# A change to a kernel

A Trainium2 kernel in raw Bass. Each change is traced through the code before it is run; then its result is given, and at the end why.

## The inputs

From the reference program:

~~~python
D_MODEL = 1024
BATCH = 1
SEQ = 256
DEPTH = 2
HEAD_DIM = 64
H_SB = 4
H_DSA = 4
H_IDX = 4
D_IDX = 64
TOPK_MAX = 256
H_SW = 8
KV_SW = 2
WINDOW = 128
BLOCK = 128
N_BRANCH = 3
N_BUCKETS = 32
MAX_DISTANCE = 128
N_MEM = 256
H_X = 4
XHEAD_DIM = 128
D_FF_DENSE = (11 * D_MODEL) // 4
N_EXPERTS = 8
TOP_K_EXPERTS = 2
D_FF_EXPERT = (7 * D_MODEL) // 2
N_DENSE_LAYERS = (DEPTH + 1) // 2
N_MOE_LAYERS = DEPTH // 2
EPS = 1e-6
IN_SIZES = (
    H_SB * HEAD_DIM, H_SB * HEAD_DIM, H_SB * HEAD_DIM,
    H_DSA * HEAD_DIM, HEAD_DIM, HEAD_DIM,
    H_IDX * D_IDX, D_IDX, H_IDX,
    H_SW * HEAD_DIM, KV_SW * HEAD_DIM, KV_SW * HEAD_DIM,
    N_BRANCH * D_MODEL,
)
N_IN = sum(IN_SIZES)
kernel_name = 'hybrid_gated_sb_dsa_swa_moe'
_drawn_inputs = setup_inputs
def setup_inputs(seed: int = 0) -> dict:
    key = jax.random.key(seed)
    ks = iter(jax.random.split(key, 32))
    D = D_MODEL
    def nrm(shape, scale):
        return jax.random.normal(next(ks), shape, jnp.float32) * scale
    def gain(shape):
        return 1.0 + nrm(shape, 0.02)
    w_a = H_SB * HEAD_DIM
    w_b = H_DSA * HEAD_DIM
    w_c = H_SW * HEAD_DIM
    w_x = H_X * XHEAD_DIM
    return {
        'x': nrm((BATCH, SEQ, D), 1.0),
        'mem': nrm((BATCH, N_MEM, D), 1.0),
        'rel_bias': nrm((N_BUCKETS, H_DSA + H_SW), 0.2),
        'norm_mix': gain((DEPTH, D)),
        'w_in': nrm((DEPTH, D, N_IN), D ** -0.5),
        'b_gate': nrm((DEPTH, N_BRANCH, D), 0.02),
        'qn_dsa': gain((DEPTH, HEAD_DIM)),
        'kn_dsa': gain((DEPTH, HEAD_DIM)),
        'qn_swa': gain((DEPTH, HEAD_DIM)),
        'kn_swa': gain((DEPTH, HEAD_DIM)),
        'sinks': nrm((DEPTH, H_SW), 0.5),
        'w_pa': nrm((DEPTH, w_a, D), w_a ** -0.5),
        'w_pb': nrm((DEPTH, w_b, D), w_b ** -0.5),
        'w_pc': nrm((DEPTH, w_c, D), w_c ** -0.5),
        'w_out': nrm((DEPTH, D, D), D ** -0.5),
        'norm_x': gain((DEPTH, D)),
        'norm_mem': gain((DEPTH, D)),
        'w_xq': nrm((DEPTH, D, w_x), D ** -0.5),
        'w_xkv': nrm((DEPTH, D, 2 * w_x), D ** -0.5),
        'w_xo': nrm((DEPTH, w_x, D), w_x ** -0.5),
        'qn_x': gain((DEPTH, XHEAD_DIM)),
        'kn_x': gain((DEPTH, XHEAD_DIM)),
        'norm_ffn': gain((DEPTH, D)),
        'w_gu_dense': nrm((N_DENSE_LAYERS, D, 2 * D_FF_DENSE), D ** -0.5),
        'w_down_dense': nrm((N_DENSE_LAYERS, D_FF_DENSE, D), D_FF_DENSE ** -0.5),
        'w_router': nrm((N_MOE_LAYERS, D, N_EXPERTS), D ** -0.5),
        'w_gu_moe': nrm((N_MOE_LAYERS, N_EXPERTS, D, 2 * D_FF_EXPERT), D ** -0.5),
        'w_down_moe': nrm((N_MOE_LAYERS, N_EXPERTS, D_FF_EXPERT, D), D_FF_EXPERT ** -0.5),
    }
def setup_inputs(seed=0):
    import zlib
    import numpy as np
    out = dict(_drawn_inputs(seed))
    spreads = {}
    factors = {'b_gate': 2.764,
     'qn_dsa': 3.494,
     'kn_dsa': 2.748,
     'qn_swa': 8.0,
     'kn_swa': 8.0,
     'sinks': 16.479,
     'norm_x': 2.776,
     'qn_x': 3.154,
     'kn_x': 8.0}
    for name, (base, spread) in spreads.items():
        noise = np.random.default_rng([zlib.crc32(name.encode()), seed]).standard_normal(out[name].shape)
        drawn = base * np.exp(spread * noise) if base else spread * noise
        out[name] = __import__('jax').numpy.asarray(drawn.astype(out[name].dtype))
    for name, factor in factors.items():
        out[name] = (out[name] * factor).astype(out[name].dtype)
    return out
~~~

## The kernel

This version passes the check below. Parts that the changes do not touch are left out, as marked.

~~~python
import math
from contextlib import ExitStack
import concourse.bass as bass
from concourse import mybir
F32 = mybir.dt.float32
F32R = mybir.dt.float32r
I32 = mybir.dt.int32
U32 = mybir.dt.uint32
ALU = mybir.AluOpType
ACT = mybir.ActivationFunctionType
AX = mybir.AxisListType
P = 128
# ... lines 13 to 18 left out
RING = 3
FC = 256
NB = 512
# ... lines 22 to 24 left out
COL = dict(qb=0, kb=256, qc=320, kc=832, qa=960, ka=1216, qi=1472, ki=1728, wi=1792, vb=1796, va=1860, vc=2116, g=2244)
# ... lines 26 to 31 left out
def tiles_of(k, n):
    for c0 in range(0, n, NB):
        cols = min(NB, n - c0)
        step = min(8, SLOT // cols, k // P)
        for r0 in range(0, k, step * P):
            yield r0, min(step, (k - r0) // P), c0, cols
def build(nc, t, out):
    L = t["gate_bias"].shape[0]
    S, D = t["x"].shape[1:]
    TT = S // P
    KC = D // P
    F_DENSE = t["dense_tiles"].shape[0] // (3 * P) * FC
    N_EXP = t["w_router"].shape[2]
# ... lines 45 to 47 left out
    assert (S, D, TT, KC) == (256, 1024, 2, 8)
# ... lines 49 to 51 left out
    for l in range(L):
        tiles = t[f"layer{l}_tiles"]
        at_word = 0
        for name, _, _, k, n in LINEARS:
            blocks[name, l] = len(plan)
            for _, kcs, _, cols in tiles_of(k, n):
                words = P * kcs * cols
                plan.append((tiles[at_word:at_word + words].rearrange("(p w) -> p w", p=P), kcs, cols))
                at_word += words
        FFN0[l] = len(plan)
        if l == 0:
            plan.extend([(None, 4, NB)] * (3 * (F_DENSE // FC)))
    order = [(name, -(-n // NB)) for name, _, _, _, n in LINEARS]
    GB0 = G0 // NB
# ... lines 66 to 71 left out
    place = [s % RING for s in range(len(plan))]
    full = [16 * (s // RING + 1) for s in range(len(plan))]
# ... lines 74 to 88 left out
    with ctx:
        def sb(name, shape, dt=F32):
            return ctx.enter_context(nc.sbuf_tensor(name, shape, dt))
        sems = {}
        def sem(name):
            if name not in sems:
                sems[name] = ctx.enter_context(nc.semaphore(name))
            return sems[name]
        raw = sb("raw", [P, RING, SLOT])
        w_hi = sb("w_hi", [P, RING, SLOT], F32R)
        w_lo = sb("w_lo", [P, RING, SLOT], F32R)
        x_sb = sb("x_sb", [P, TT, D])
        z = sb("z", [P, TT, N_IN])
        scratch = sb("scratch", [P, 6144])
        hT_hi = sb("hT_hi", [P, KC, S], F32R)
        hT_lo = sb("hT_lo", [P, KC, S], F32R)
        headsT = sb("headsT", [P, 15, S])
        mem_kv = sb("mem_kv", [P, 2, 1024])
        o_hi = sb("o_hi", [P, KC, S], F32R)
        o_lo = sb("o_lo", [P, KC, S], F32R)
        consts = sb("consts", [P, 6, P])
        gains = sb("gains", [P, 64])
        hgain = sb("hgain", [P, 256])
        sel_add = sb("sel_add", [P, 3 * P])
        sink = sb("sink", [P, 8])
        w_router = sb("w_router", [P, KC, N_EXP])
        st = sb("st", [P, 192])
        n_iter = sb("n_iter", [1, 2], I32)
        idx8 = sb("idx8", [P, TT, 8], U32)
        row_no = sb("row_no", [P, 2 * TT], U32)
        ident, after_tri, ones, before_tri, iota, causal_add = (consts[:, i, :] for i in range(6))
        ps = ctx.enter_context(nc.psum_tensor("ps", [P, 8, NB], F32))
        psf = ps[:, :, :].rearrange("p b n -> p (b n)")
        expert_rows = nc.dram_tensor("rows_of_experts", ((2 * N_EXP + 1) * P, D), F32, kind="Internal").ap()
        sc = scratch[:, :]
        xn = sc[:, 0:2048].rearrange("p (t d) -> p t d", t=TT)
        hTf = sc[:, 2048:4096].rearrange("p (k s) -> p k s", k=KC)
        mem_n = mem_kv
        memT = sc[:, 4096:6144].rearrange("p (k s) -> p k s", k=KC)
# ... lines 128 to 140 left out
        def load_slot(sp, s):
            src, kcs, n = plan[s]
            sp.dma_start(raw[:, place[s], 0:kcs * n], src).then_inc(sem(f"raw_full{place[s]}"), 16)
        def load_ffn(sp, buf, full, tiles, n):
            sp.dma_start(buf, tiles[bass.ds(n * P, P), :]).then_inc(sem(full), 16)
        def sp_dense(sp, s0, tiles, n):
            def load(s, k, c=0):
                sp.wait_ge(sem("lo_done"), c * 3 + (s - RING + 1))
                load_ffn(sp, raw[:, place[s], :], f"raw_full{place[s]}", tiles, c * 3 + k)
            for half in range(2):
                load(s0 + half, half)
            with sp.Fori(1, n) as c:
# ... lines 153 to 157 left out
        def moe_raw(p):
            return z_flat[:, p * SLOT:(p + 1) * SLOT] if p < RING else raw[:, (MOE0 + p - RING) % RING, :]
        def moe_ring(k):
            return (MOE0 + k - 1) % RING
        def sp_moe(sp, tiles):
            def load(p, row):
                load_ffn(sp, moe_raw(p), f"moe_full{p}", tiles, row)
            def chunk(e, u, d, lo):
                for k in range(3):
                    sp.wait_ge(sem("lo_done"), lo + (k - 6))
                    load(3 * d + k, e * MOE + (u * 6 + 3 * d + k))
            sp.wait_ge(sem("merged"), L)
# ... lines 170 to 172 left out
            for k in range(2):
                sp.wait_ge(sem("lo_done"), MOE0 + k + 1)
# ... lines 175 to 177 left out
            with sp.Fori(2, N_MOE // 2) as u:
                for d in range(2):
                    chunk(0, u, d, u * 6 + (MOE0 + 3 * d))
            sp.wait_ge(sem("routed"), 1)
            n_it = sp.value_load(n_iter[0:1, 0:1], min_val=N_EXP, max_val=2 * N_EXP)
            with sp.Fori(1, n_it) as it:
                with sp.Fori(0, N_MOE // 2) as u:
                    for d in range(2):
                        chunk(it % N_EXP, u, d, it * MOE + (u * 6 + (MOE0 + 3 * d)))
# ... lines 187 to 200 stand in the diff
            sp_moe(sp, t["moe_tiles"])
            for n in range(2 * TT):
                h, i = n // TT, n % TT
                sp.wait_ge(sem("x_final"), n + 1)
                sp.dma_start(out[0, i * P:(i + 1) * P, h * NB:(h + 1) * NB], x_sb[:, i, h * NB:(h + 1) * NB]) \
                    .then_inc(sem("stored"), 16)
            sp.wait_ge(sem("stored"), 16 * 2 * TT)
# ... lines 208 to 211 left out
        def load_memory(eng, l):
            eng.dma_start(mem_n[:, :, :], t["mem"][0].rearrange("(t p) d -> p t d", p=P)).then_inc(sem(f"mem{l}_in"), 16)
# ... lines 214 to 223 left out
        def clear_rows(pool, l):
            pool.memset(z[:, 0, 0:D], 0.0).then_inc(sem("z_zero"), 1)
            pool.wait_ge(sem("z_zero"), 1)
            pool.dma_start(expert_rows.rearrange("(b p) d -> p b d", p=P),
                           z[:, 0:1, 0:D].to_broadcast([P, 2 * N_EXP + 1, D])).then_inc(sem("rows_put"), 16)
        def load_rows(pool, block):
            pool.dma_start(xg_sb, expert_rows[bass.ds(block * P, P), :]).then_inc(sem("xg_in"), 16)
        def pool_moe(pool):
# ... lines 232 to 234 left out
            for k in range(2 * TT):
                pool.indirect_dma_start(expert_rows, bass.IndirectOffsetOnAxis(row_no[:, k:k + 1], 0), xn[:, k % TT, :],
                                        None).then_inc(sem("rows_out"), 16)
            pool.wait_ge(sem("rows_out"), 16 * 2 * TT)
            pool.wait_ge(sem("routed"), 1)
            n_it = pool.value_load(n_iter[0:1, 0:1], min_val=N_EXP, max_val=2 * N_EXP)
            with pool.Fori(1, n_it) as m:
                pool.wait_ge(sem("rows_T"), m)
                load_rows(pool, m)
# ... lines 244 to 251 stand in the diff
            pool.wait_ge(sem("g_split"), 1)
            for k in range(2 * TT):
                j, i = k // TT, k % TT
                pool.wait_ge(sem(f"y_back{k}"), 16)
                if j:
                    pool.wait_ge(sem("x_part"), i + 1)
                pool.tensor_scalar(yg[:, k, :], yg[:, k, :], g_other[:, j, i:i + 1], None, ALU.mult)
                pool.drain()
                pool.tensor_tensor(x_sb[:, i, :], x_sb[:, i, :], yg[:, k, :], ALU.add).then_inc(sem("x_part"), 1)
# ... lines 261 to 277 left out
        def pool_program(pool):
# ... lines 279 to 283 left out
            for l in range(L):
                if l:
                    pool.wait_ge(sem("merged"), l)
# ... lines 287 to 297 left out
            pool.wait_ge(sem("merged"), L)
# ... lines 299 to 303 left out
        def act_split(act, ring, width, raw_v, free_v):
            act.wait_ge(sem(f"raw_full{ring}"), raw_v)
            if free_v is not None:
                act.wait_ge(sem("mm_done"), free_v)
            act.activation(w_hi[:, ring, 0:width], raw[:, ring, 0:width], ACT.Copy).then_inc(sem("hi_done"), 1)
# ... lines 309 to 312 left out
        def act_split_to(act, cnt, end):
            while cnt.n < end:
                s = cnt.n
                _, kcs, n = plan[s]
                act_split(act, place[s], kcs * n, full[s], s - RING + 1 if s >= RING else None)
                cnt.n += 1
        def dve_split_to(v, cnt, end):
            while cnt.n < end:
                s = cnt.n
                _, kcs, n = plan[s]
                dve_split(v, place[s], kcs * n, s + 1)
                cnt.n += 1
# ... lines 325 to 328 left out
        def ahead(split_to, eng, cnt, last, limit):
            split_to(eng, cnt, min(last + RING, limit))
        RS_N = {"mix": 2, "mem": 2, "heads": 30, "xk": 8, "x": 2, "xq": 8, "ffn": 2}
        RS_AT = {key: n for n, key in enumerate((name, l) for l in range(L) for name in RS_N if l == 0 or name != "mem")}
        def rs_cols(name):
            return slice(30, 32) if name == "mem" else slice(0, RS_N[name])
        def act_rsqrt(act, name, l):
# ... lines 336 to 339 left out
            act.activation(rstd[:, c], tmp[:, c], ACT.Exp, scale=-0.5).then_inc(sem("rs0"), 1)
# ... lines 341 to 344 left out
        def dve_newton(v, name, l, dst=None):
# ... lines 346 to 353 left out
            return v.tensor_tensor(rstd[:, c] if dst is None else dst, rstd[:, c], tmp[:, c], ALU.mult)
        def dve_sumsq(v, src, i, col):
            v.tensor_tensor_reduce(sc[:, 0:1024], src[:, i, :], src[:, i, :], 1.0, 0.0, ALU.mult, ALU.add,
                                   ss[:, col + i:col + i + 1])
            v.drain()
        def wait_evac(pe, blk, i):
# ... lines 360 to 367 stand in the diff
                for k in ks:
                    for i in range(TT):
                        ins = pe.transpose(psf[:, k * S + i * P:k * S + (i + 1) * P], src[:, i, k * P:(k + 1) * P],
                                           ident)
                ins.then_inc(sem(name + "_T"), 1)
        def halves(nchunk=KC):
            return [(i, slice(i * nchunk // 2, (i + 1) * nchunk // 2)) for i in range(2)]
        psT = psf[:, 0:KC * S].rearrange("p (k s) -> p k s", k=KC)
        GAIN = {"mix": 0, "mem": 1, "x": 2, "ffn": 3}
        def dve_gain(v, name, l, dst=hTf):
            g0 = (GAIN[name] * L + l) * KC
            for i, ks in halves():
                v.wait_ge(sem(name + "_T"), 2 * l + i + 1)
                g = gains[:, g0 + ks.start:g0 + ks.stop].unsqueeze(2)
                v.tensor_tensor(dst[:, ks, :], psT[:, ks, :], bc(g, [P, KC // 2, S]), ALU.mult) \
                    .then_inc(sem(name + "_F"), 1)
        def act_hi(act, name, l, src, ready, nchunk=KC, mm=None, dst=hT_hi):
            for i, ks in halves(nchunk):
                if mm is not None:
                    act.wait_ge(sem("mm_done"), mm)
                act.wait_ge(sem(ready), 2 * l + i + 1)
                act.activation(dst[:, ks, :], src[:, ks, :], ACT.Copy).then_inc(sem(name + "_H"), 1)
        def dve_lo(v, name, l, src, nchunk=KC):
            for i, ks in halves(nchunk):
                v.wait_ge(sem(name + "_H"), 2 * l + i + 1)
                v.tensor_tensor(hT_lo[:, ks, :], src[:, ks, :], hT_hi[:, ks, :].bitcast(F32), ALU.subtract) \
                    .then_inc(sem(name + "_L"), 1)
        def pe_products(pe, acc, hk, wk, start, stop, hi=hT_hi, lo=hT_lo, x_lo=None, w_low=None):
            for j, ((k, cols), (wh, _)) in enumerate(zip(hk, wk)):
                pe.matmul(acc, hi[:, k, cols], wh, start=start and j == 0, stop=False)
            if x_lo is not None:
                pe.wait_ge(sem(x_lo[0]), x_lo[1])
            for (k, cols), (wh, _) in zip(hk, wk):
                pe.matmul(acc, lo[:, k, cols], wh, start=False, stop=False)
            if w_low is not None:
                pe.wait_ge(sem(w_low[0]), w_low[1])
            for j, ((k, cols), (_, wl)) in enumerate(zip(hk, wk)):
                ins = pe.matmul(acc, hi[:, k, cols], wl, start=False, stop=stop and j == len(hk) - 1)
            return ins
        def pe_block_slot(pe, s, k0, first, final, blk, x_lo=None, hi=hT_hi, lo=hT_lo):
# ... lines 408 to 411 left out
            for i in range(TT):
                if first:
                    wait_evac(pe, blk - 1, i)
                cols = slice(i * P, (i + 1) * P)
                ins = pe_products(pe, ps[:, LIN + i, 0:n], [(k0 + k, cols) for k in range(kcs)],
# ... lines 417 to 421 left out
        def pe_linear(pe, name, l, k0=0, h_ready=None, part=None, hi=hT_hi, lo=hT_lo):
            s, nblk, per = slots_of(name, l)
            for n in range(*(part or (0, nblk * per))):
# ... lines 425 to 428 left out
                    x_lo = (h_ready + "_L", 2 * l + h + 1)
                pe_block_slot(pe, s + n, k0 + 4 * h, h == 0, h == per - 1 or plan[s + n][1] == KC, blk0[name, l] + b, x_lo,
                              hi, lo)
        def dve_linear(v, cnt, name, l, take, limit, b0=0, b1=None):
# ... lines 433 to 442 stand in the diff
            def take(b, i):
                dst = z[:, i, b * NB:(b + 1) * NB]
                if b < GB0 - 1:
                    return v.tensor_scalar(dst, ps[:, LIN + i, :], norm_rs[:, i:i + 1], None, ALU.mult)
                return v.scalar_tensor_tensor(dst, ps[:, LIN + i, :], norm_rs[:, i:i + 1], z[:, 1, b * NB:(b + 1) * NB],
# ... lines 448 to 453 left out
        def pe_dense(pe, s0, n):
            def gate_up(c, half, x_lo=None):
                s, ring = c * 3 + (s0 - 1 + half), place[s0 + 2 + half]
                if isinstance(c, int) and c == 0:
                    s, ring = s0 + half, place[s0 + half]
# ... lines 459 to 461 left out
                for i in range(TT):
                    cols = slice(i * P, (i + 1) * P)
                    ins = pe_products(pe, ps[:, 4 + i, :], [(4 * half + k, cols) for k in range(4)],
                                      [(wh[:, k, :], wl[:, k, :]) for k in range(4)], half == 0, half == 1,
                                      x_lo=x_lo if i == 0 else None, w_low=("lo_done", s + 1) if i == 0 else None)
                ins.then_inc(sem("mm_done"), 1)
            def turn(c):
                pe.wait_ge(sem("act_done"), c + 1)
                for i in range(TT):
                    for f in range(2):
                        ins = pe.transpose(ps[:, 6, (f * TT + i) * P:(f * TT + i + 1) * P],
                                           a_sb[:, i, f * P:(f + 1) * P], ident)
                ins.then_inc(sem("aT_turned"), 1)
            def down(c, s, ring, first, last):
# ... lines 476 to 479 left out
                for i in range(TT):
                    for h in range(2):
                        cols = slice(h * NB, (h + 1) * NB)
                        ins = pe_products(pe, ps[:, 2 * i + h, :], [(f, slice(i * P, (i + 1) * P)) for f in range(2)],
                                          [(wh[:, f, cols], wl[:, f, cols]) for f in range(2)], first, last,
# ... lines 485 to 493 left out
            for half in range(2):
                pe.wait_ge(sem("ffn_H"), half + 1)
                gate_up(0, half, x_lo=("ffn_L", half + 1))
# ... lines 497 to 516 left out
        def act_dense(act, s0, n):
            def split(c, base):
                act_split(act, place[base], SLOT, c * 16 + full[base],
                          c * 3 + (base - RING + 1))
# ... lines 521 to 526 left out
            def aT(c):
                act.wait_ge(sem("aT_turned"), c + 1)
                act.activation(aT_hi[:, :, :], psA(TT), ACT.Copy).then_inc(sem("aT_hi"), 1)
# ... lines 530 to 544 left out
        def at(ip, par, per):
            return ip * (2 * per) + par * per
        def col_of(par):
            return slice(par * P, (par + 1) * P)
        def pe_turn_chunk(pe):
            for f in range(2):
                ins = pe.transpose(ps[:, 6, f * P:(f + 1) * P], a_sb[:, 0, f * P:(f + 1) * P], ident)
            ins.then_inc(sem("aT_turned"), 1)
        def pe_moe_down(pe, first, last, lo_v, aT_v, ring=None):
            ring = moe_ring(2) if ring is None else ring
# ... lines 555 to 558 left out
            for h in range(2):
                cols = slice(h * NB, (h + 1) * NB)
                ins = pe_products(pe, ps[:, h, :], [(f, slice(0, P)) for f in range(2)],
                                  [(wh[:, f, cols], wl[:, f, cols]) for f in range(2)], first, last,
# ... lines 563 to 565 left out
        def pe_moe_gate_up(pe, par, k, ring, bank, lo_v, x_lo=None):
# ... lines 567 to 572 left out
        def pe_moe_chunk(pe, ip, par, u, d, x_lo=None):
            off, coff, c = at(ip, par, MOE), at(ip, par, N_MOE), u * 2 + d
            static = isinstance(c, int)
# ... lines 576 to 579 left out
            if static and c == 1 and not first_expert(ip, par):
                pe.wait_ge(sem("y_sb"), at(ip, par, 1))
            pe_moe_down(pe, static and c == 1, static and c == 0, off + (u * 6 + (3 * d + MOE0 + 2)), coff + (c + N_DENSE))
        def first_expert(ip, par):
            return isinstance(ip, int) and 2 * ip + par == 0
        def pe_turn_rows(pe, n):
            pe.wait_ge(sem("xg_in"), n * 16)
            for k in range(KC):
                ins = pe.transpose(psG[:, k, :], xg_sb[:, k * P:(k + 1) * P], ident)
            ins.then_inc(sem("rows_T"), 1)
        def pe_expert(pe, ip, par):
            n = at(ip, par, 1)
            pe.wait_ge(sem("hg_H"), n + 1)
            if first_expert(ip, par):
                for k in range(2):
                    pe_moe_gate_up(pe, par, k, (MOE0 + k) % RING, 4, MOE0 + k + 1, ("hg_L", 1) if k == 0 else None)
            else:
                pe_moe_chunk(pe, ip, par, 0, 0, ("hg_L", n + 1))
            pe_moe_chunk(pe, ip, par, 0, 1)
            pe_moe_chunk(pe, ip, par, 1, 0)
            pe_turn_rows(pe, n + 1)
            pe_moe_chunk(pe, ip, par, 1, 1)
            with pe.Fori(2, N_MOE // 2) as u:
                pe_moe_chunk(pe, ip, par, u, 0)
                pe_moe_chunk(pe, ip, par, u, 1)
        def pe_moe(pe):
            pe.wait_ge(sem("first_hot"), 1)
            pe.wait_ge(sem("xn_rows"), 1)
            for k in range(KC):
                for i in range(TT):
# ... lines 610 to 621 stand in the diff
                for par in range(2):
                    pe_expert(pe, ip, par)
            pe.wait_ge(sem("act_done"), n_pair * (2 * N_MOE) + N_DENSE)
            pe_turn_chunk(pe)
            lo_v, aT_v = n_pair * (2 * MOE) + MOE0, n_pair * (2 * N_MOE) + N_DENSE
# ... lines 627 to 630 left out
            for h in range(2):
                cols = slice(h * NB, (h + 1) * NB)
                pe_products(pe, ps[:, h, :], [(f, slice(0, P)) for f in range(2)],
                            [(wh[:, f, cols], wl[:, f, cols]) for f in range(2)], False, True, hi=aT_hi, lo=aT_lo,
                            x_lo=("aT_split", aT_v) if h == 0 else None, w_low=("lo_done", lo_v) if h == 0 else None) \
                    .then_inc(sem("last_y"), 1)
            pe.wait_ge(sem("last_to_token"), 1)
            for h in range(2):
                pe.wait_ge(sem("last_y_sb"), h + 1)
                for i in range(TT):
                    pe.matmul(ps[:, LAST[h][i], :], last_to_token[:, i * P:(i + 1) * P], y_sb[:, h * NB:(h + 1) * NB],
                              start=True, stop=True).then_inc(sem("spread"), 1)
        def moe_order(split, act_of, aT_of, hook, first, fori):
            def chunk(u, d, between=None):
# ... lines 645 to 647 left out
                if between is not None:
# ... lines 649 to 663 left out
        def act_moe_split(act, p, ring, full_v, free_v):
            act.wait_ge(sem(f"moe_full{p}"), full_v)
            act.wait_ge(sem("mm_done"), free_v)
            act.activation(w_hi[:, ring, :], moe_raw(p), ACT.Copy).then_inc(sem("hi_done"), 1)
# ... lines 668 to 670 left out
        def act_aT(act, n):
            act.wait_ge(sem("aT_turned"), n)
            act.activation(aT_hi[:, :, 0:P], psA(1), ACT.Copy).then_inc(sem("aT_hi"), 1)
        def act_rows_hi(act, n, par):
            act.wait_ge(sem("rows_T"), n)
            act.activation(hT_hi[:, :, col_of(par)], psG, ACT.Copy).then_inc(sem("hg_H"), 1)
        def act_y(act, mm_v):
            act.wait_ge(sem("mm_done"), mm_v)
            act.activation(y_sb, psf[:, 0:1024], ACT.Copy).then_inc(sem("y_sb"), 1)
        def act_expert(act, ip, par):
            off, coff, full, n = at(ip, par, MOE), at(ip, par, N_MOE), at(ip, par, MOE // 6 * 16), at(ip, par, 1)
            first = first_expert(ip, par)
            def split(u, d, k):
                if first and isinstance(u, int) and u + d == 0:
                    act_moe_split(act, k, (MOE0 + k) % RING, 16, MOE0 + k - 2)
# ... lines 686 to 689 left out
            def silu(u, d):
                skipped = first and isinstance(u, int) and 2 * u + d == 1
                act_silu(act, 5 - d, off + (u * 6 + (3 * d + MOE0 - 2 + skipped)))
            def aT(u, d):
                act_aT(act, coff + (u * 2 + (d + N_DENSE)))
# ... lines 695 to 702 stand in the diff
                    act_rows_hi(act, n + 2, 1 - par)
            moe_order(split, silu, aT, hook, first, act.Fori)
# ... lines 705 to 714 stand in the diff
                for par in range(2):
                    act_expert(act, ip, par)
            act_moe_split(act, 2, moe_ring(0), n_pair * (MOE // 3 * 16), n_pair * (2 * MOE) + (MOE0 - 3))
            act_silu(act, 5, n_pair * (2 * MOE) + (MOE0 - 2))
            act_aT(act, n_pair * (2 * N_MOE) + N_DENSE)
            act.wait_ge(sem("rows_put"), n_pair * 32)
            for h in range(2):
                act.wait_ge(sem("last_y"), h + 1)
                act.activation(y_sb[:, h * NB:(h + 1) * NB], ps[:, h, :], ACT.Copy).then_inc(sem("last_y_sb"), 1)
# ... lines 724 to 738 left out
        def dve_expert(v, ip, par):
            off, coff, n = at(ip, par, MOE), at(ip, par, N_MOE), at(ip, par, 1)
            first = first_expert(ip, par)
            def split(u, d, k):
                if first and isinstance(u, int) and u + d == 0:
                    dve_moe_split(v, k, (MOE0 + k) % RING, MOE0 + k + 1)
                    return
                dve_moe_split(v, 3 * d + k, moe_ring(k), off + (u * 6 + (3 * d + k + MOE0)))
            def gated(u, d):
                dve_gated(v, 5 - d, coff + (u * 2 + (d + N_DENSE)))
            def aT(u, d):
                dve_aT(v, coff + (u * 2 + (d + N_DENSE)))
            def hook(what):
                if what == "first rows":
                    dve_rows_lo(v, 1, 0)
                elif what == "rows":
# ... lines 755 to 763 stand in the diff
                    dve_expert(v, ip, par)
            dve_moe_split(v, 2, moe_ring(0), n_pair * (2 * MOE) + MOE0)
            dve_gated(v, 5, n_pair * (2 * N_MOE) + N_DENSE)
            dve_aT(v, n_pair * (2 * N_MOE) + N_DENSE)
            v.wait_ge(sem("x_part"), 2 * TT)
            for n in range(2 * TT):
                h, i = n // TT, n % TT
                dst = x_sb[:, i, h * NB:(h + 1) * NB]
# ... lines 772 to 774 left out
        def add_to_x(v):
            def take(b, i):
                dst = x_sb[:, i, b * NB:(b + 1) * NB]
# ... lines 778 to 786 left out
        psC = {tt: psf[:, 2 * NB:2 * NB + 8 * W[tt]].rearrange("p (h s) -> p h s", h=8) for tt in (0, 1)}
        psPT = psf[:, 0:2 * H * P].rearrange("p (s h q) -> p s h q", s=2, h=H)
        PT = sc[:, 3072:6144].rearrange("p (s h q) -> p s h q", s=2, h=H)
        psO = psf[:, 4 * NB:4 * NB + 6 * P].rearrange("p (c q) -> p c q", c=6)
        GATE_AT = (COL["g"], G0 + 3 * NB, G0 + 5 * NB, N_IN)
# ... lines 792 to 815 left out
        last_to_token = sc[:, 5632:5888]
        yg = sc[:, 0:4096].rearrange("p (k d) -> p k d", k=2 * TT)
        psG = psf[:, 1024:2048].rearrange("p (k s) -> p k s", k=KC)
# ... lines 819 to 828 left out
        g2 = rt[:, 164:172]
# ... lines 830 to 837 left out
        def pe_heads(pe, l):
            pe.wait_ge(sem("heads_n"), l + 1)
            pe.wait_ge(sem("mem_F"), 2 * l + 2)
            for j in range(8):
                for i in range(TT):
                    ins = pe.transpose(psf[:, j * S + i * P:j * S + (i + 1) * P], heads_n[:, i, j * P:(j + 1) * P], ident)
            ins.then_inc(sem("heads2_T"), 1)
        def pe_heads_a(pe, l):
            wait_evac(pe, blk0["in", l] + 3, 1)
            for j, col in enumerate((COL["qa"], COL["qa"] + P, COL["ka"], COL["ka"] + P)):
                for i in range(TT):
                    c = 4 * NB + j * S + i * P
                    ins = pe.transpose(psf[:, c:c + P], z[:, i, col:col + P], ident)
# ... lines 851 to 853 left out
            for j in range(3):
                for i in range(TT):
                    src = z[:, i, COL["qi"] + j * P:COL["qi"] + (j + 1) * P] if j < 2 else ki_twice[:, i, :]
                    ins = pe.transpose(psf[:, j * S + i * P:j * S + (i + 1) * P], src, ident)
# ... lines 858 to 860 left out
        def pe_mixers(pe, l):
            pe.wait_ge(sem("heads1_sb"), l + 1)
            pe.wait_ge(sem("heads3_sb"), l + 1)
            for i in range(2):
                for p in range(2):
                    r = slice(64 * p, 64 * p + 64)
# ... lines 867 to 870 left out
            for tt in range(TT):
                for i in range(2):
                    for p in range(2):
                        r = slice(64 * p, 64 * p + 64)
# ... lines 875 to 881 left out
            for p in range(2):
                pe.matmul(ps[:, p, :], after_tri, T3[:, p * NB:(p + 1) * NB], start=True, stop=False)
# ... lines 884 to 890 left out
            for i in range(2):
                for p in range(2):
                    v0 = COL["va"] + (2 * i + p) * HD
                    o = ps[64 * p:64 * p + 64, 5, i * S:(i + 1) * S]
                    pe.matmul(o, z[:, 0, v0:v0 + HD], T1[:, p * NB + i * S:p * NB + (i + 1) * S],
# ... lines 896 to 913 left out
        def pe_scores(pe, l, tt):
            w, q = W[tt], slice(tt * P, (tt + 1) * P)
            for i in range(2):
                for p in range(2):
                    r = slice(64 * p, 64 * p + 64)
                    pe.matmul(psB[tt][:, p, i, :], headsT[r, QB + i, q], headsT[r, KB, 0:w], start=True, stop=True)
            for i in range(4):
                for g in range(2):
                    if tt == 1 and g == 0 and i == 2:
                        pe.wait_ge(sem("oT_L"), 3 * l + 1)
                    r = slice(64 * g, 64 * g + 64)
# ... lines 925 to 927 left out
        def pe_turn_probs(pe, l, tt):
            pe.wait_ge(sem("probs"), 2 * l + 2 - tt)
            for s in range(W[tt] // P):
                for h in range(H):
                    ins = pe.transpose(psPT[:, s, h, :], probs(tt)[:, h, s * P:(s + 1) * P], ident)
# ... lines 933 to 947 left out
        def pe_cross_keys(pe, l):
            pe.wait_ge(sem("k_normed"), l + 1)
            for h in range(4):
                for i in range(TT):
                    c = (8 + h) * S + i * P
                    ins = pe.transpose(psf[:, c:c + P], xk_n[:, i, h * P:(h + 1) * P], ident)
            ins.then_inc(sem("x_keys_T"), 1)
        def pe_cross(pe, l):
            wait_evac(pe, blk0["xq", l], 1)
            for h in range(4):
                for i in range(TT):
                    c = h * S + i * P
                    ins = pe.transpose(psf[:, c:c + P], xq_n[:, i, h * P:(h + 1) * P], ident)
# ... lines 961 to 968 left out
            for i in range(TT):
                pe.wait_ge(sem("x_probs"), 2 * l + i + 1)
                for m in range(2):
                    for h in range(4):
                        ins = pe.transpose(psXT[:, m, h, i * P:(i + 1) * P], xP[:, 4 * i + h, m * P:(m + 1) * P],
                                           ident)
# ... lines 975 to 978 left out
            for h in range(4):
                for m in range(2):
                    ins = pe.matmul(psXO[:, h, :], xv_n[:, m, h * P:(h + 1) * P], xPT[:, m, h, :],
                                    start=m == 0, stop=m == 1)
# ... lines 983 to 999 stand in the diff
                pe_heads_a(pe, l)
                pe_linear(pe, "in", l, part=(9, 10))
                pe_mixers(pe, l)
                pe.wait_ge(sem("oT_L"), 3 * l + 3)
# ... lines 1004 to 1011 stand in the diff
                pe_linear(pe, "xq", l, h_ready="x")
                pe_cross(pe, l)
                pe.wait_ge(sem("xo_L"), 2 * l + 2)
                pe_linear(pe, "xo", l)
                pe_turn(pe, "ffn", x_sb, blk=blk0["xo", l])
# ... lines 1017 to 1019 left out
            for h in range(2):
                pe.wait_ge(sem("xT_sb"), h + 1)
                for i in range(TT):
                    for k in range(4 * h, 4 * h + 4):
                        ins = pe.matmul(ps[:, 4 + i, 0:8], hTf[:, k, i * P:(i + 1) * P], w_router[:, k, :],
                                        start=k == 0, stop=k == KC - 1)
# ... lines 1026 to 1033 left out
        def act_memory(act, l, b, i):
# ... lines 1035 to 1038 left out
            act.activation(mem_kv[:, b, i * NB:(i + 1) * NB], ps[:, LIN + i, :], ACT.Copy,
# ... lines 1040 to 1043 left out
        def act_heads(act, cnt, l):
# ... lines 1045 to 1047 left out
            act.activation(headsT[:, QB:QB + 8, :].rearrange("p b s -> p (b s)"), psf[:, 0:8 * S], ACT.Copy) \
# ... lines 1049 to 1051 left out
            for i in range(TT):
                ins = act.activation(ki_twice[:, i, :].rearrange("p (r d) -> p r d", r=2), bc(ki[:, i], [P, 2, HD]), ACT.Copy)
# ... lines 1054 to 1056 left out
            act.activation(headsT[:, QA:QA + 4, :].rearrange("p b s -> p (b s)"), psf[:, 4 * NB:4 * NB + 4 * S], ACT.Copy) \
                .then_inc(sem("heads1_sb"), 1)
            act.wait_ge(sem("heads3_T"), l + 1)
            act.activation(headsT[:, QI:QI + 3, :].rearrange("p b s -> p (b s)"), psf[:, 0:3 * S], ACT.Copy) \
                .then_inc(sem("heads3_sb"), 1)
            act_split_to(act, cnt, s0 + 13)
        def act_exps(act, l, n, tt):
            pr = probs(tt)
            act.wait_ge(sem("row_max"), 2 * l + n + 1)
            for h in range(H):
                act.activation(pr[:, h, :], pr[:, h, :], ACT.Exp, bias=negm[:, h:h + 1],
                               accum_out=rsum[:, h:h + 1])
            act.activation(s8[:, 0:8], s8[:, 0:8], ACT.Exp).then_inc(sem("exps"), 1)
        def act_probs_T(act, l, n):
            act.wait_ge(sem("probs_T0"), 2 * l + n + 1)
            act.activation(PT[:, 0, :, :], psPT[:, 0, :, :], ACT.Copy).then_inc(sem("pT0_sb"), 1)
        def act_out_hi(act, l, n, tt):
            act.wait_ge(sem("bc_out"), 2 * l + n + 1)
            act.activation(o_hi[:, 2:8, tt * P:(tt + 1) * P], psO, ACT.Copy).then_inc(sem("oT_H"), 1)
# ... lines 1076 to 1079 left out
        def act_mixers(act, cnt, l):
# ... lines 1081 to 1089 left out
            act.activation(T1, T1, ACT.Exp, scale=-1.0)
# ... lines 1091 to 1093 left out
            act.activation(IDX[1].rearrange("p h s -> p (h s)"), psf[:, 4 * NB:6 * NB], ACT.Relu, scale=0.125) \
# ... lines 1095 to 1101 left out
            act.activation(T1, T2, ACT.Exp).then_inc(sem("a_exp"), 1)
# ... lines 1103 to 1105 left out
            act.activation(o_hi[:, 0:2, :], ps[:, 5, :].rearrange("p (c s) -> p c s", c=2), ACT.Copy) \
# ... lines 1107 to 1122 left out
        def act_cross(act, l):
            act.wait_ge(sem("x_queries_T"), l + 1)
            act.activation(headsT[:, 0:4, :].rearrange("p b s -> p (b s)"), psf[:, 0:4 * S], ACT.Copy) \
                .then_inc(sem("x_qT"), 1)
            act_rsqrt(act, "xq", l)
            for g in range(8):
                if g % 4 == 0:
                    act.wait_ge(sem("x_max"), 2 * l + g // 4 + 1)
                ins = act.activation(xP[:, g, :], psX[:, g, :], ACT.Exp, bias=negm[:, g:g + 1], scale=rstd[:, g:g + 1],
                                     accum_out=rsum[:, g:g + 1])
                if g % 4 == 3:
                    ins.then_inc(sem("x_exps"), 1)
            act.wait_ge(sem("x_probs_T"), 2 * l + 1)
            act.activation(xPT[:, 0, :, :], psXT[:, 0, :, :], ACT.Copy).then_inc(sem("x_pT0"), 1)
# ... lines 1137 to 1143 stand in the diff
                s0 = blocks["in", l]
                act_split_to(act, cnt, s0 + (1 if l == 0 else RING))
                act_hi(act, "mix", l, hTf, "mix_F")
                act_split_to(act, cnt, s0 + RING)
                act_rsqrt(act, "mix", l)
# ... lines 1149 to 1162 left out
                act_hi(act, "mrg", l, psT, "mrg_T", mm=end_of("pc", l))
# ... lines 1164 to 1167 left out
                act.activation(headsT[:, 4:8, :].rearrange("p b s -> p (b s)"), psf[:, 8 * S:12 * S], ACT.Copy) \
# ... lines 1169 to 1172 left out
                act_split_to(act, cnt, lim + (2 if l == 0 else 0))
# ... lines 1174 to 1177 left out
                else:
                    for i, ks in halves():
                        act.wait_ge(sem("ffn_T"), 2 * l + i + 1)
                        act.activation(hTf[:, ks, :], psT[:, ks, :], ACT.Copy).then_inc(sem("xT_sb"), 1)
                    act_rsqrt(act, "ffn", l)
                    act.wait_ge(sem("ffn_rs"), l + 1)
                    for i in range(TT):
                        ins = act.activation(xn[:, i, :], xn[:, i, :], ACT.Copy, scale=norm_rs[:, 6 + i:7 + i])
# ... lines 1186 to 1215 left out
        def dve_gate(v, l, j, i):
            n, c0 = min(NB, N_IN - G0 - j * NB), G0 + j * NB
# ... lines 1218 to 1251 left out
        def dve_mixers(v, cnt, l):
            g0 = gate0[l]
            dve_split_to(v, cnt, g0 - 1)
# ... lines 1255 to 1269 left out
            dve_split_to(v, cnt, g0)
# ... lines 1271 to 1276 left out
            v.tensor_tensor(T2, psf[:, 0:3 * NB], T2, ALU.add).then_inc(sem("a_logs"), 1)
            dve_split_to(v, cnt, g0 + 1)
# ... lines 1279 to 1283 left out
            dve_split_to(v, cnt, g0 + 2)
# ... lines 1285 to 1288 left out
            dve_split_to(v, cnt, g0 + 3)
# ... lines 1290 to 1292 left out
            dve_split_to(v, cnt, g0 + 5)
# ... lines 1294 to 1298 left out
            dve_split_to(v, cnt, g0 + 7)
            v.wait_ge(sem("probs_T1"), l + 1)
            v.tensor_copy(PT[:, 1, :, :], psPT[:, 1, :, :]).then_inc(sem("pT1_sb"), 1)
            dve_split_to(v, cnt, g0 + 8)
# ... lines 1303 to 1306 left out
            dve_split_to(v, cnt, g0 + 9)
# ... lines 1308 to 1311 left out
            dve_split_to(v, cnt, g0 + 11)
            dve_gate(v, l, 4, 0)
            dve_gate(v, l, 4, 1)
            dve_split_to(v, cnt, end_of("gate", l) + 2)
# ... lines 1316 to 1318 left out
        def dve_masked(v, l, n, tt):
            pr, w = probs(tt), W[tt]
            v.wait_ge(sem("scores"), 2 * l + n + 1)
            cols = slice(2 * P - w, 2 * P)
            v.scalar_tensor_tensor(pr[:, 0:4, :].rearrange("p (b i) s -> p b i s", b=2), psB[tt], 0.125,
                                   bias[:, 0, 0:4, cols].rearrange("p (b i) s -> p b i s", b=2), ALU.mult, ALU.add)
            v.scalar_tensor_tensor(pr[:, 4:6, :], psC[tt][:, 0:2, :], 0.125, bias[:, 0, 4:6, cols], ALU.mult, ALU.add)
            v.scalar_tensor_tensor(pr[:, 6:12, :], psC[tt][:, 2:8, :], 0.125, bias[:, 1, :, cols], ALU.mult, ALU.add)
# ... lines 1327 to 1329 left out
        def dve_row_max(v, l, tt, between=None):
            pr = probs(tt)
            v.tensor_reduce(mx[:, 0:6], pr[:, 0:6, :], AX.X, ALU.max)
            if between is not None:
# ... lines 1334 to 1348 left out
        def dve_out_lo(v, l, n, tt):
            v.wait_ge(sem("oT_H"), 3 * l + n + 2)
            q = slice(tt * P, (tt + 1) * P)
            v.tensor_tensor(o_lo[:, 2:8, q], psO, o_hi[:, 2:8, q].bitcast(F32), ALU.subtract).then_inc(sem("oT_L"), 1)
        def dve_merge(v, cnt, l, lim):
            for j, name in enumerate(("pa", "pb", "pc")):
                s, nblk, per = slots_of(name, l)
                for b in range(nblk):
# ... lines 1357 to 1365 stand in the diff
                            v.wait_ge(sem("mm_done"), last + 1)
                        g = gates[:, i, j * D + b * NB:j * D + (b + 1) * NB]
                        m = xn[:, i, b * NB:(b + 1) * NB]
                        prod = sc[:, 2048 + i * NB:2048 + (i + 1) * NB]
                        v.tensor_tensor(prod if j else m, ps[:, LIN + i, :], g, ALU.mult).then_inc(sem("evac"), 1)
# ... lines 1371 to 1377 stand in the diff
            v.tensor_tensor(sq.rearrange("p (t d) -> p t d", t=TT), xk_n, xk_n, ALU.mult)
            v.drain()
            v.tensor_reduce(ss[:, 0:8], sq.rearrange("p (h d) -> p h d", d=P), AX.X, ALU.add)
            dve_var(v, "xk", P)
# ... lines 1382 to 1392 left out
        def dve_cross(v, cnt, l):
# ... lines 1394 to 1399 left out
            dve_split_to(v, cnt, end_of("xq", l) + 2)
# ... lines 1401 to 1403 left out
            tiles = [slice(0, 4), slice(4, 8)]
# ... lines 1405 to 1419 left out
        def dve_hT(v, name, l):
# ... lines 1421 to 1423 left out
            for i in range(TT):
                dve_sumsq(v, x_sb, i, 0)
            dve_var(v, name, D)
        def dve_router(v):
# ... lines 1428 to 1444 left out
            for i in range(TT):
                v.tensor_tensor(g2[:, i:i + 1], top8[:, i, 1:2], top8[:, i, 0:1], ALU.subtract)
# ... lines 1447 to 1473 left out
            v.tensor_tensor(g2[:, 0:2], g2[:, 0:2], norm_rs[:, 6:8], ALU.mult).then_inc(sem("top_two"), 1)
        def dve_last(v):
# ... lines 1476 to 1485 left out
            v.wait_ge(sem("gate_exp"), 1)
            v.tensor_scalar(g2[:, 2:4], g2[:, 0:2], 1.0, None, ALU.add)
            v.drain()
            v.reciprocal(g2[:, 4:6], g2[:, 2:4])
# ... lines 1490 to 1497 left out
        def dve_program(v):
            cnt = Count()
            for l in range(L):
                lim = FFN0[l]
# ... lines 1502 to 1611 left out
        for r0, kcs, c0, cols in tiles_of(k, n):
# ... lines 1613 to 1664 left out
~~~

## The check

Each version is built for the chip and then run in the instruction-level simulator with its race detector on. The run must end, and the outputs must be finite and agree with the reference within bounds. A version can fail by a data race, a semaphore race, a deadlock, NaN or inf, wrong values, a read of memory that it has not written, or a refusal by the build. The simulator fills memory that was never written with NaN and refuses most reads of bytes that still belong to an earlier tile.

## Change 1, to the kernel above

~~~diff
--- before.py
+++ after.py
@@ -187,14 +187,21 @@
             sp.wait_ge(sem("lo_done"), n_it * MOE + (MOE0 + 2 - 6))
             load(2, 2)
         def sp_program(sp):
-            sp.dma_start(consts[:, :, :], t["c_tiles"].rearrange("i p n -> p i n")).then_inc(sem("const_in"), 16)
+            def load_x(h):
+                cols = slice(h * NB, (h + 1) * NB)
+                sp.dma_start(x_sb[:, :, cols], t["x"][0].rearrange("(t p) d -> p t d", p=P)[:, :, cols]).then_inc(sem("x_in"), 16)
+            sp.dma_start(ident, t["c_tiles"][0]).then_inc(sem("ident_in"), 16)
+            load_x(0)
             for l in range(L):
                 for s in range(blocks["in", l], FFN0[l]):
                     if s >= RING:
                         name, count = low_done(s - RING)
                         sp.wait_ge(sem(name), count)
                     load_slot(sp, s)
+                    if s == 0:
+                        load_x(1)
                     if s == RING - 1:
+                        sp.dma_start(consts[:, 1:, :], t["c_tiles"][1:].rearrange("i p n -> p i n")).then_inc(sem("const_in"), 16)
                         load_memory(sp, 0)
                 if l == 0:
                     sp_dense(sp, FFN0[0], t["dense_tiles"], N_DENSE)
@@ -244,8 +251,8 @@
                 pool.wait_ge(sem("y_sb"), m)
                 pool.dma_start(expert_rows[bass.ds(m * P - P, P), :], y_sb).then_inc(sem("rows_put"), 16)
             pool.wait_ge(sem("rows_T"), n_it)
+            load_rows(pool, n_it)
             pool.wait_ge(sem("rows_put"), n_it * 16)
-            load_rows(pool, n_it)
             for k in range(2 * TT):
                 pool.indirect_dma_start(yg[:, k, :], None, expert_rows, bass.IndirectOffsetOnAxis(row_no[:, k:k + 1], 0)) \
                     .then_inc(sem(f"y_back{k}"), 16)
@@ -360,8 +367,10 @@
             if blk >= 0:
                 by, count = evacs[blk][i]
                 pe.wait_ge(sem(by), count)
-        def pe_turn(pe, name, src, nchunk=KC, blk=None):
+        def pe_turn(pe, name, src, nchunk=KC, blk=None, halves_in=None):
             for half in range(2):
+                if halves_in is not None:
+                    pe.wait_ge(sem(halves_in[half][0]), halves_in[half][1])
                 if blk is not None:
                     wait_evac(pe, blk + half, 1)
                 ks = range(half * nchunk // 2, (half + 1) * nchunk // 2)
@@ -433,10 +442,11 @@
             s, nblk, per = slots_of(name, l)
             for b in range(b0, b1 or nblk):
                 last = s + (b + 1) * per - 1
-                ahead(dve_split_to, v, cnt, last, limit)
+                ahead(dve_split_to, v, cnt, last - 1, limit)
                 blk = blk0[name, l] + b
                 v.wait_ge(sem("tile0_done"), blk + 1)
                 take(b, 0).then_inc(sem("evac"), 1)
+                ahead(dve_split_to, v, cnt, last, limit)
                 v.wait_ge(sem("mm_done"), last + 1)
                 take(b, 1).then_inc(sem("evac"), 1)
         def take_in(v):
@@ -610,12 +620,12 @@
                     ins = pe.matmul(psG[:, k, :], xn[:, i, k * P:(k + 1) * P], first_hot[:, i, :],
                                     start=i == 0, stop=i == TT - 1)
             ins.then_inc(sem("rows_T"), 1)
-            for par in range(2):
-                pe_expert(pe, 0, par)
+            pe_expert(pe, 0, 0)
             pe.wait_ge(sem("last_hot"), 1)
             for i in range(TT):
                 ins = pe.transpose(ps[:, 7, i * P:(i + 1) * P], last_hot[:, i, :], ident)
             ins.then_inc(sem("last_T"), 1)
+            pe_expert(pe, 0, 1)
             pe.wait_ge(sem("routed"), 1)
             n_pair = pe.value_load(n_iter[0:1, 1:2], min_val=N_EXP // 2, max_val=N_EXP)
             with pe.Fori(1, n_pair) as ip:
@@ -695,8 +705,13 @@
             def hook(what):
                 if what == "first rows":
                     act_rows_hi(act, 1, 0)
+                    act.wait_ge(sem("top_two"), 1)
+                    act.activation(g2[:, 0:2], g2[:, 0:2], ACT.Exp).then_inc(sem("gate_exp"), 1)
                 elif what == "y":
-                    if not (isinstance(ip, int) and ip == 0):
+                    if isinstance(ip, int):
+                        act.wait_ge(sem("last_T"), 1)
+                        act.activation(last_to_token, ps[:, 7, 0:2 * P], ACT.Copy).then_inc(sem("last_to_token"), 1)
+                    else:
                         act.wait_ge(sem("rows_put"), n * 16)
                     act_y(act, off + (MOE0 + 2))
                 elif what == "rows":
@@ -705,10 +720,6 @@
         def act_moe(act):
             for par in range(2):
                 act_expert(act, 0, par)
-            act.wait_ge(sem("top_two"), 1)
-            act.activation(g2[:, 0:2], g2[:, 0:2], ACT.Exp).then_inc(sem("gate_exp"), 1)
-            act.wait_ge(sem("last_T"), 1)
-            act.activation(last_to_token, ps[:, 7, 0:2 * P], ACT.Copy).then_inc(sem("last_to_token"), 1)
             act.wait_ge(sem("routed"), 1)
             n_pair = act.value_load(n_iter[0:1, 1:2], min_val=N_EXP // 2, max_val=N_EXP)
             with act.Fori(1, n_pair) as ip:
@@ -755,9 +766,9 @@
                     dve_rows_lo(v, n + 2, 1 - par)
             moe_order(split, gated, aT, hook, first, v.Fori)
         def dve_moe(v):
-            for par in range(2):
-                dve_expert(v, 0, par)
+            dve_expert(v, 0, 0)
             dve_last(v)
+            dve_expert(v, 0, 1)
             n_pair = v.value_load(n_iter[0:1, 1:2], min_val=N_EXP // 2, max_val=N_EXP)
             with v.Fori(1, n_pair) as ip:
                 for par in range(2):
@@ -983,17 +994,19 @@
                 if h % 2:
                     ins.then_inc(sem("xo_T"), 1)
         def pe_program(pe):
-            pe.wait_ge(sem("const_in"), 16)
+            pe.wait_ge(sem("ident_in"), 16)
             for l in range(L):
                 if l:
                     pe.wait_ge(sem("ffn_added"), l)
-                if l == 0:
-                    pe.wait_ge(sem("x_in"), 16)
-                pe_turn(pe, "mix", x_sb)
+                    pe_turn(pe, "mix", x_sb)
+                else:
+                    pe_turn(pe, "mix", x_sb, halves_in=(("x_in", 16), ("x_in", 32)))
                 pe_linear(pe, "in", l, h_ready="mix", part=(0, 4))
                 pe.wait_ge(sem(f"mem{l}_in"), 16)
                 pe.wait_ge(sem("mix_F"), 2 * l + 2)
                 pe_turn(pe, "mem", mem_n)
+                if l == 0:
+                    pe.wait_ge(sem("const_in"), 16)
                 pe_linear(pe, "in", l, part=(4, 8))
                 pe_heads(pe, l)
                 pe_linear(pe, "in", l, part=(8, 9))
@@ -1004,8 +1017,7 @@
                 pe_linear(pe, "pa", l, hi=o_hi, lo=o_lo)
                 pe_linear(pe, "pb", l, k0=2, hi=o_hi, lo=o_lo)
                 pe_linear(pe, "pc", l, k0=4, hi=o_hi, lo=o_lo)
-                pe.wait_ge(sem("merged"), l + 1)
-                pe_turn(pe, "mrg", xn)
+                pe_turn(pe, "mrg", xn, halves_in=(("merged_half", l + 1), ("merged", l + 1)))
                 pe_linear(pe, "out", l, h_ready="mrg")
                 pe_turn(pe, "x", x_sb, blk=blk0["out", l])
                 pe_cross_keys(pe, l)
@@ -1137,7 +1149,6 @@
             act_hi(act, "xo", l, psXO, "xo_T", 4, end_of("xq", l))
         def act_program(act):
             cnt = Count()
-            act.dma_start(x_sb[:, :, :], t["x"][0].rearrange("(t p) d -> p t d", p=P)).then_inc(sem("x_in"), 16)
             act.dma_start(gains[:, :], t["gain_tiles"]).then_inc(sem("gains"), 16)
             for l in range(L):
                 lim = FFN0[l]
@@ -1357,9 +1368,9 @@
                     end = COL["g"] + j * D + (b + 1) * NB
                     v.wait_ge(sem("gates"), 3 * l + (1 if end <= GATE_AT[1] else 2 if end <= GATE_AT[2] else 3))
                     last = s + (b + 1) * per - 1
-                    dve_split_to(v, cnt, min(last + RING, lim))
                     blk = blk0[name, l] + b
                     for i in range(TT):
+                        dve_split_to(v, cnt, min(last + RING - 1 + i, lim))
                         if i == 0:
                             v.wait_ge(sem("tile0_done"), blk + 1)
                         else:
@@ -1371,7 +1382,8 @@
                         v.drain()
                         if j:
                             ins = v.tensor_tensor(m, m, prod, ALU.add)
-            ins.then_inc(sem("merged"), 1)
+                    if j == 2:
+                        ins.then_inc(sem(("merged_half", "merged")[b]), 1)
         def dve_cross_keys_ss(v):
             v.drain()
             sq = sc[:, 0:1024]
~~~

### Trace

1. Hunks in order.
   - `sp_program`: `consts` is loaded as `ident` (`ident_in`) and the other five planes (`const_in`). `x_sb` comes in two column halves, both incrementing `x_in`.
   - `pool_moe`: `load_rows(pool, n_it)` moves ahead of the `rows_put` wait.
   - `pe_turn` gains `halves_in`.
   - `dve_linear`: split-ahead is divided around tile 0.
   - `pe_moe`, `act_expert`, `act_moe`, `dve_moe`: the `last_hot`, `gate_exp` and `last_to_token` work moves between experts 0 and 1.
   - `pe_program`: waits change to `ident_in`, `x_in` 16 then 32, a later `const_in`, and `merged_half`.
   - `act_program`: the x DMA is removed.
   - `dve_merge`: splits move per tile, with a new `merged_half` increment.

2. Constants. `sp.dma_start(ident, t["c_tiles"][0])` writes plane 0, and `consts[:, 1:, :]` is written after slot 2 is queued. PE's transposes for "mix" and "mem" use `ident` only, after `ident_in` 16. PE then waits `const_in` 16 before `part=(4, 8)`, hence before the mixers use `after_tri`. `const_in` still totals 16, so PE's wait at 16 keeps its meaning for planes 1 to 5. Nothing printed reads plane 0 elsewhere. This closes.

3. The x load. In SP's order: `ident`, `load_x(0)` with `x_in` +16, slot 0, `load_x(1)` with `x_in` +16, slot 1, slot 2. Is there a wait between the two x loads? The only wait in the slot loop is under `if s >= RING:`, and at s = 0 with RING = 3 it is skipped. Slot 0's completion is not awaited either. Both x DMAs can therefore be in flight together on one semaphore.

4. The readers. PE runs `pe_turn(pe, "mix", x_sb, halves_in=(("x_in", 16), ("x_in", 32)))` for l = 0. At half 0 it waits `x_in` ≥ 16, then transposes k = 0..3, columns 0:512, of both row tiles. What can make up that 16? The Trainium skill's DMA page says a semaphore climbs as each SDMA engine finishes, that completion is not FIFO per issuing engine, and that two DMAs in flight on one semaphore can fill each other's count. Each x half has 128 partitions outermost, so k = 16 engines each. Suppose `load_x(0)` has 15 increments and its slowest engine is outstanding, while `load_x(1)` has posted one on a faster engine. Then `x_in` = 16 and PE reads `x_sb[:, :, 0:512]` with eight partitions possibly not landed. The half 1 wait at 32 is sound, since it needs all increments; the half 0 wait at 16 is not.

5. Does another line order the pair? PE's earlier wait is `ident_in` 16, and the ident DMA is a separate transfer issued before `load_x(0)`. It shows nothing about the x load. Nothing else precedes the first transpose on PE. The old code had one x DMA, so 16 was its full count. DVE's sum of squares is on a line left out. The PE wait alone suffices for the finding.

6. Other DMA semaphores, for comparison. `raw_full{place}` is one per slot, `y_back{k}` one per gather, and `rows_out` and `stored` are awaited only at their totals. `x_in` now differs from all of these.

7. Pool. The early load reads block n_it (at most 16 of 17 blocks). Puts in the loop at m = 1..n_it-1 write blocks 0..n_it-2, so there is no overlap. The scatter was awaited at `rows_out` 16·2·TT = 64. `rows_T` ≥ n_it shows that `xg_sb` was consumed, and PE had itself awaited `xg_in` up to (n_it-1)·16 before that. Gathers still follow `rows_put` n_it·16: one clear plus n_it-1 puts. Closed.

8. MoE order. Could ACT's `last_T` wait lock up? Is the "y" hook reached for expert 0? PE waits `y_sb` ≥ n only if not the first expert, and Pool uses `y_sb` 1 for block 0, with n_it-1 puts. So y starts at expert 1. PE issues the `last_T` transposes after expert 0 and before expert 1, and DVE runs `dve_last` after its expert 0. `gate_exp` comes from ACT's "first rows" hook, which needs `top_two` from before the experts. The cycle does not form on the printed lines; `dve_last`'s first lines are left out. `last_to_token` is incremented once. Bank 7 is outside the experts' banks 0 to 6.

9. SP needs `routed` before it loads expert 1, so the old order already required it earlier than `dve_last`. Moving `dve_last` thus leaves SP's supply of expert 1 unaffected.

10. `merged_half`. At j = 2, b = 0, the i = 1 add increments `merged_half`; at b = 1, `merged`. Half 0 of "mrg" reads xn columns 0:512 and writes banks 0 and 1 while DVE may still read the LIN banks for block 1. The existing "x" turn at half 0 awaits only block 0 of "out", while block 1 is read from the same `LIN + i` banks. LIN is thus apart from banks 0 and 1. Half 1 waits `merged`, after every evacuation. Closed.

11. Split-ahead. Before tile 0, `min(last - 1 + RING, limit)` splits slots through last + 1, which includes the block's last slot, so PE is never starved. In the merge, i = 0 gives last + 2 and i = 1 gives last + 3, the former amount. Closed.

12. Weighing. The fault met first is at the start of the kernel: `x_in` ≥ 16 can be met by increments of either x half. It holds on the program text whatever the timing, so a race detector should see it on the first wait. A data race on the columns would be its consequence; the direct form is a wait that different increments can meet. The forecast is a semaphore race on `x_in`.

Verdict before the run: it fails with a semaphore race (chance of passing: 7 in 100).

### Result

The version failed with a semaphore race.

~~~text
SemaphoreRace: PE (I-3543) waits for semaphore $101 x_in >= 16, which can be met by SP (I-53) (incremented it to 16) and also by SP (I-55) (incremented it to 32): on hardware the wait may pass after either.
~~~

## Trying a fix

Step 4 found this: in the message, PE's `x_in` >= 16 can be met by SP I-53, half 0, or by I-55, half 1, whose total is 32. Each half needs its own count; the other printed DMA semaphores do not show the slip.

~~~diff
--- before.py
+++ after.py
@@ -190,5 +190,6 @@
             def load_x(h):
                 cols = slice(h * NB, (h + 1) * NB)
-                sp.dma_start(x_sb[:, :, cols], t["x"][0].rearrange("(t p) d -> p t d", p=P)[:, :, cols]).then_inc(sem("x_in"), 16)
+                sp.dma_start(x_sb[:, :, cols], t["x"][0].rearrange("(t p) d -> p t d", p=P)[:, :, cols]) \
+                    .then_inc(sem(("x_half", "x_in")[h]), 16)
             sp.dma_start(ident, t["c_tiles"][0]).then_inc(sem("ident_in"), 16)
             load_x(0)
@@ -1001,5 +1002,5 @@
                     pe_turn(pe, "mix", x_sb)
                 else:
-                    pe_turn(pe, "mix", x_sb, halves_in=(("x_in", 16), ("x_in", 32)))
+                    pe_turn(pe, "mix", x_sb, halves_in=(("x_half", 16), ("x_in", 16)))
                 pe_linear(pe, "in", l, h_ready="mix", part=(0, 4))
                 pe.wait_ge(sem(f"mem{l}_in"), 16)
~~~

Each semaphore now has one DMA and is awaited at its full 16, so neither half can fill the other's count, and both stay in flight. One semaphore is added. A left-out wait for `x_in` at 16, if there is one, can still be met; DVE's sum of squares likely follows `mix_T`, which covers both halves. That, and faults the first message hid, are the remaining risks. Chance of passing: 80 in 100.

The patched version passed the check.

The pass confirms that `x_half` and `x_in`, one DMA each, cure the fault, with no order between the two loads and nothing of the change given up; the patched version was not run on a chip. "Each half needs its own count" is too strong: an SP wait for half 0 before `load_x(1)` would also order the increments, but would lose their overlap. That DVE's sum of squares follows `mix_T` was a guess at left-out lines, which the pass does not prove.

## Why change 1 failed

For a wait for at least a count, an increment that it did not count is safe when it is ordered after the wait or after the increments that it counted; half 1's increments had neither order. The rule is the checker's, and the Trainium skill's DMA page supports it. Before the change, a single x DMA, issued on ACT, made 16 the full count. On a chip, PE could transpose partitions of the first half that have not landed; for this kernel that is not run.

The trace in hindsight. The forecast was right, and steps 3 to 5 decided it: nothing orders the two x loads, and `ident_in` says nothing about x.

Step 9 holds. In `sp_moe`, `sp.wait_ge(sem("routed"), 1)` precedes `with sp.Fori(1, n_it) as it:`, and the old `dve_moe` ran expert 1, which needs those loads, before `dve_last`. The old version passed, so `routed` came before `dve_last`, although the line that increments it is left out. Step 1 is wrong on ACT's part: `gate_exp` moves into the "first rows" hook of expert 0, and `last_to_token` into the "y" hook, which by step 8 is first reached in expert 1; neither stands between experts 0 and 1. In step 2, "Nothing printed reads plane 0 elsewhere" is too wide: PE's later transposes, those of `pe_heads` for one, read `ident` as well. They follow PE's own wait for `ident_in`, so the step's conclusion stands.

Step 8's closing rests on left-out lines of `dve_last`, as it says. The patched version keeps the early `load_rows`, the reordered experts, the moved splits and `merged_half` as the change wrote them. Its pass shows that the simulator accepted them together; no run tested any of them alone.

To carry over. When one DMA is split into several that increment the same semaphore, check whether a later part's increments can help to meet a wait for a partial count before the earlier part is complete. A wait for the full total, a semaphore per part, or an order that holds the later part back until the earlier one is complete or the wait has passed is safe.
